# A change to a kernel

A Trainium2 kernel in Tile. Each change is traced through the code before it is run; then its result is given, and at the end why.

## The inputs

From the reference program:

~~~python
D_MODEL = 2048
BATCH = 1
SEQ = 512
DEPTH = 1
D_MIX = D_MODEL
NSA_WIDTH = D_MIX // 2
NSA_HEAD_DIM = 64
NSA_HEADS = NSA_WIDTH // NSA_HEAD_DIM
NSA_KV_HEADS = 4
NSA_GROUP = NSA_HEADS // NSA_KV_HEADS
NSA_KV_WIDTH = NSA_KV_HEADS * NSA_HEAD_DIM
CMP_BLOCK = 32
CMP_STRIDE = 16
CMP_HIDDEN = 4 * NSA_HEAD_DIM
SEL_BLOCK = 64
SEL_TOP = 8
SEL_BONUS = 1.0e4
WINDOW = 512
Q_BLOCK = 128
HGRN_WIDTH = D_MIX - NSA_WIDTH
HGRN_HEAD_DIM = 128
HGRN_HEADS = HGRN_WIDTH // HGRN_HEAD_DIM
HGRN_CHUNK = 64
EPS = 1e-6
NEG_INF = -1e30
IN_SPLITS = [NSA_WIDTH] + [NSA_KV_WIDTH] * 6 + [3 * NSA_HEADS, NSA_WIDTH] + [HGRN_WIDTH] * 4
D_IN = sum(IN_SPLITS)
kernel_name = "hymba_nsa_hgrn2_layer"
_drawn_inputs = setup_inputs
def setup_inputs(seed: int = 0) -> dict:
    key = jax.random.key(seed)
    ks = jax.random.split(key, 16)
    nrm = lambda k, shape, s: jax.random.normal(k, shape, dtype=jnp.float32) * s
    gain = lambda k, shape: 1.0 + nrm(k, shape, 0.02)
    return {
        "x": nrm(ks[0], (BATCH, SEQ, D_MODEL), 1.0),
        "norm_in": gain(ks[1], (DEPTH, D_MODEL)),
        "w_in": nrm(ks[2], (DEPTH, D_MODEL, D_IN), D_MODEL ** -0.5),
        "cmp_pe_k": nrm(ks[3], (DEPTH, CMP_BLOCK, NSA_HEAD_DIM), 0.1),
        "cmp_w1_k": nrm(ks[4], (DEPTH, CMP_BLOCK * NSA_HEAD_DIM, CMP_HIDDEN), (CMP_BLOCK * NSA_HEAD_DIM) ** -0.5),
        "cmp_w2_k": nrm(ks[5], (DEPTH, CMP_HIDDEN, NSA_HEAD_DIM), CMP_HIDDEN ** -0.5),
        "cmp_pe_v": nrm(ks[6], (DEPTH, CMP_BLOCK, NSA_HEAD_DIM), 0.1),
        "cmp_w1_v": nrm(ks[7], (DEPTH, CMP_BLOCK * NSA_HEAD_DIM, CMP_HIDDEN), (CMP_BLOCK * NSA_HEAD_DIM) ** -0.5),
        "cmp_w2_v": nrm(ks[8], (DEPTH, CMP_HIDDEN, NSA_HEAD_DIM), CMP_HIDDEN ** -0.5),
        "lower_bounds": nrm(ks[9], (DEPTH + 1, HGRN_WIDTH), 0.1),
        "nsa_out_norm": gain(ks[10], (DEPTH, NSA_WIDTH)),
        "hgrn_out_norm": gain(ks[11], (DEPTH, HGRN_WIDTH)),
        "w_out": nrm(ks[12], (DEPTH, D_MIX, D_MODEL), D_MIX ** -0.5),
        "final_norm": gain(ks[13], (D_MODEL,)),
    }
def setup_inputs(seed=0):
    import zlib
    import numpy as np
    out = dict(_drawn_inputs(seed))
    spreads = {}
    factors = {'norm_in': 2.769,
     'cmp_pe_k': 8.0,
     'nsa_out_norm': 32.608,
     'hgrn_out_norm': 31.459,
     'final_norm': 7.692,
     'cmp_pe_v': 4.57}
    for name, (base, spread) in spreads.items():
        noise = np.random.default_rng([zlib.crc32(name.encode()), seed]).standard_normal(out[name].shape)
        drawn = base * np.exp(spread * noise) if base else spread * noise
        out[name] = __import__('jax').numpy.asarray(drawn.astype(out[name].dtype))
    for name, factor in factors.items():
        out[name] = (out[name] * factor).astype(out[name].dtype)
    return out
~~~

## The kernel

This version passes the check below.

~~~python
from contextlib import ExitStack
import numpy as np
import concourse.bass as bass
import concourse.tile as tile
from concourse import mybir
from concourse._compat import with_exitstack
from concourse.masks import make_identity
FP32 = mybir.dt.float32
F32R = mybir.dt.float32r
I32 = mybir.dt.int32
AF = mybir.ActivationFunctionType
ALU = mybir.AluOpType
AX = mybir.AxisListType
P = 128
S = 512
D = 2048
NT = S // P
NK = D // P
HEADS = 16
GROUPS = 4
DH = 64
HH = 8
EPS = 1e-6
BIG = 1e30
WCOLS = 1024
WBUF = 10
NSLAB = 38
PJ = 4
AHEAD = 2
FILL = (62, 62.5, 62, 41)
KWB = 4
EVA = "AD"
C_Q, C_KC, C_VC, C_KS, C_VS, C_KW, C_VW, C_GT, C_ZA = 0, 1024, 1280, 1536, 1792, 2048, 2304, 2560, 2608
C_QH, C_FH, C_IH, C_ZH = 3632, 4656, 5680, 6704
@with_exitstack
def hymba_layer(ctx: ExitStack, tc: tile.TileContext, x, norm_in, w_in, pe_k, w1_k, w2_k,
                pe_v, w1_v, w2_v, lower_bounds, nsa_norm, hgrn_norm, w_out, final_norm, out):
    nc = tc.nc
    x2 = x.rearrange("b t d -> (b t) d")
    out2 = out.rearrange("b t d -> (b t) d")
    w_in2 = w_in.rearrange("l d c -> (l d) c")
    w_out2 = w_out.rearrange("l d c -> (l d) c")
    const = ctx.enter_context(tc.tile_pool(name="const", bufs=1))
    big = ctx.enter_context(tc.tile_pool(name="big", bufs=1))
    slab = ctx.enter_context(tc.tile_pool(name="slab", bufs=NSLAB))
    small = ctx.enter_context(tc.tile_pool(name="small", bufs=2))
    psum = ctx.enter_context(tc.tile_pool(name="psum", bufs=1, space=bass.MemoryType.PSUM))
    cnt = [0, 0]
    def nm(s):
        cnt[0] += 1
        return f"{s}_{cnt[0]}"
    def sl(dt=FP32):
        return slab.tile([P, 512], dt, name=nm("s"), tag="s")
    def b8(tag, dt=FP32):
        return big.tile([P, 2048], dt, name=nm(tag), tag=tag, bufs=1)
    def b4(tag, bufs, dt=FP32):
        return big.tile([P, WCOLS], dt, name=nm(tag), tag=tag, bufs=bufs)
    def pj():
        return psum.tile([P, 512], FP32, name=nm("pj"), tag="pj", bufs=PJ)
    def ps_lp():
        return psum.tile([P, 512], FP32, name=nm("lp"), tag="lp", bufs=2)
    def ps_tp():
        return psum.tile([P, 512], FP32, name=nm("tp"), tag="tp", bufs=1)
    def ps_ot():
        return psum.tile([P, 512], FP32, name=nm("ot"), tag="ot", bufs=1)
    def sm(n, tag, dt=FP32, bufs=2):
        return small.tile([P, n], dt, name=nm(tag), tag=tag, bufs=bufs)
    def run(*gens):
        st = [[g, t, 0.0] for g, t in gens]
        while st:
            e = min(st, key=lambda e: e[2] / e[1])
            try:
                c = next(e[0])
                e[2] = max([o[2] / o[1] for o in st if o is not e]) * e[1] + 1e-6 if c is None else e[2] + c
            except StopIteration:
                st.remove(e)
    def chain(*gens):
        for g in gens:
            yield from g
    def upto(gen, cost):
        while cost > 0:
            c = next(gen, None)
            if c is None:
                return
            cost -= c
            yield c
    ident = const.tile([P, P], FP32, name="ident")
    make_identity(nc, ident)
    def rsqrt(ss, n, inv, tag, bufs=2):
        a = sm(n, tag + "a", bufs=bufs)
        nc.vector.tensor_scalar(a, ss, inv, EPS, ALU.mult, ALU.add)
        yi = sm(n, tag + "i", I32, bufs=bufs)
        nc.vector.tensor_scalar(yi, a.bitcast(I32), 1, None, ALU.logical_shift_right)
        nc.vector.tensor_scalar(yi, yi, -1, 0x5F3759DF, ALU.mult, ALU.add)
        y = yi.bitcast(FP32)
        t = sm(n, tag + "t", bufs=bufs)
        for _ in range(3):
            nc.vector.tensor_tensor(t, y, y, ALU.mult)
            nc.vector.tensor_tensor(t, t, a, ALU.mult)
            nc.vector.tensor_scalar(t, t, -0.5, 1.5, ALU.mult, ALU.add)
            nc.vector.tensor_tensor(y, y, t, ALU.mult)
        return y
    warm = const.tile([1, 1], FP32, name="warm")
    nc.vector.memset(warm, 0.0)
    nc.scalar.activation(warm, warm, AF.Exp)
    rows_g = const.tile([16, P], FP32, name="rows_g")
    nc.sync.dma_start(out=rows_g, in_=norm_in.rearrange("l (k d) -> (l k) d", d=P))
    def load_raw(src, k0, kt, c0, c, eng=None):
        raw = b4("w", WBUF)[:, 0:kt * c].rearrange("p (k c) -> p k c", k=kt)
        (eng or nc.sync).dma_start(out=raw, in_=src[k0 * P:(k0 + kt) * P, c0:c0 + c].rearrange("(k p) c -> p k c", p=P))
        return raw
    FIRST = ((0, 2), (2, 2), (4, 4), (8, 4), (12, 4))
    xt, first_w = [], []
    for k0, kt in FIRST:
        cs = slice(k0 * P, (k0 + kt) * P)
        first_w.append(load_raw(w_in2, k0, kt, C_KC, 256))
        if kt == 2:
            w = b4("w", WBUF).rearrange("p (t c) -> p t c", t=NT)
            nc.sync.dma_start(out=w, in_=x2[:, cs].rearrange("(t p) c -> p t c", p=P))
            xt.append([w[:, t, :] for t in range(NT)])
        else:
            xt.append([sl() for _ in range(NT)])
            for t in range(NT):
                nc.sync.dma_start(out=xt[-1][t], in_=x2[t * P:(t + 1) * P, cs])
    rows = const.tile([64, P], FP32, name="rows")
    for r0, src in ((0, lower_bounds.rearrange("l (h d) -> (l h) d", d=P)),
                    (16, pe_k.rearrange("l (u i) d -> (l u) (i d)", i=2)),
                    (32, pe_v.rearrange("l (u i) d -> (l u) (i d)", i=2)),
                    (48, nsa_norm.rearrange("l (h d) -> (l h) d", d=P)),
                    (56, hgrn_norm.rearrange("l (h d) -> (l h) d", d=P))):
        nc.sync.dma_start(out=rows[r0:r0 + src.shape[0], :], in_=src)
    colp = ps_tp()
    nc.tensor.transpose(colp[:, 0:16], rows_g, ident[0:16, 0:16])
    col = const.tile([P, 80], FP32, name="col")
    nc.vector.tensor_copy(col[:, 0:16], colp[:, 0:16])
    hT = [[], []]
    for q in range(4):
        for part, tag in enumerate(("hh", "hl")):
            v = b8(f"{tag}{q}", F32R).rearrange("p (k t) -> p k t", k=4)
            hT[part] += [v[:, k, :] for k in range(4)]
    def split(src_ps, g, hi, lo):
        nc.scalar.mul(hi, src_ps, g)
        nc.vector.scalar_tensor_tensor(lo, src_ps, g, hi.bitcast(FP32), ALU.mult, ALU.subtract)
    def x_turn(c):
        k0, kt = FIRST[c]
        for k in range(kt):
            kk = k0 + k
            tps = (ps_lp, ps_tp, pj, ps_lp, ps_ot, pj)[kk % 6]()
            for t in range(NT):
                nc.tensor.transpose(tps[:, t * P:(t + 1) * P], xt[c][t][:, k * P:(k + 1) * P], ident)
            split(tps, col[:, kk:kk + 1], hT[0][kk], hT[1][kk])
    ss_in = const.tile([P, NT, 5], FP32, name="ss_in")
    def x_squares(c):
        n = FIRST[c][1] * P
        for t in range(NT):
            junk = sl()
            nc.scalar.activation(junk[:, 0:n], xt[c][t], AF.Square, accum_out=ss_in[:, t, c:c + 1])
    rs = const.tile([P, 2, NT], FP32, name="rs")
    rs_bc = const.tile([P, 512], FP32, name="rs_bc")
    def x_norm():
        ss = sm(NT, "ss")
        nc.vector.tensor_reduce(ss, ss_in, AX.X, ALU.add)
        nc.vector.tensor_copy(rs[:, 0, :], rsqrt(ss, NT, 1.0 / D, "rx"))
        nc.vector.tensor_scalar(rs[:, 1, :], rs[:, 0, :], 0.5, None, ALU.mult)
        bp = ps_tp()
        for t in range(NT):
            nc.tensor.transpose(bp[:, t * P:(t + 1) * P], rs[:, 0, t:t + 1].broadcast_to([P, P]), ident)
        nc.scalar.copy(rs_bc, bp)
    lbt = const.tile([P, 4, 8], FP32, name="lbt")
    lbB, lbA = lbt[:, 1], lbt[:, 3]
    def consts():
        colp = ps_tp()
        nc.tensor.transpose(colp[:, 0:64], rows, ident[0:64, 0:64])
        nc.vector.tensor_copy(col[:, 16:80], colp[:, 0:64])
        l0, l1 = col[:, 16:24], col[:, 24:32]
        mx = lbt[:, 0]
        nc.vector.tensor_tensor(mx, l0, l1, ALU.max)
        nc.vector.tensor_tensor(lbt[:, 1], l0, mx, ALU.subtract)
        nc.vector.tensor_tensor(lbt[:, 2], l1, mx, ALU.subtract)
        nc.scalar.activation(lbt[:, 1:3], lbt[:, 1:3], AF.Exp)
        nc.vector.tensor_tensor(lbt[:, 2], lbt[:, 2], lbt[:, 1], ALU.add)
        nc.vector.reciprocal(lbt[:, 2], lbt[:, 2])
        nc.vector.tensor_tensor(lbt[:, 0], lbt[:, 1], lbt[:, 2], ALU.mult)
        nc.vector.tensor_scalar(lbB, lbt[:, 0], -0.5, 0.5, ALU.mult, ALU.add)
        nc.vector.tensor_scalar(lbA, lbt[:, 0], 0.5, 0.5, ALU.mult, ALU.add)
    dist = const.tile([P, 512], FP32, name="dist")
    nc.gpsimd.iota(dist, pattern=[[-1, 512]], base=384, channel_multiplier=1,
                   allow_small_or_imprecise_dtypes=True)
    mbias = const.tile([P, 512], FP32, name="mbias")
    nc.gpsimd.memset(mbias, 0.0)
    nc.gpsimd.affine_select(out=mbias, in_=mbias, pattern=[[-1, 512]], compare_op=ALU.is_ge,
                            fill=BIG, base=384, channel_multiplier=1)
    distc = const.tile([P, NT, 32], FP32, name="distc")
    nc.gpsimd.iota(distc, pattern=[[P, NT], [-16, 32]], base=-31, channel_multiplier=1,
                   allow_small_or_imprecise_dtypes=True)
    maskc = const.tile([P, NT, 32], FP32, name="maskc")
    nc.gpsimd.memset(maskc, 0.0)
    nc.gpsimd.affine_select(out=maskc, in_=maskc, pattern=[[P, NT], [-16, 32]], compare_op=ALU.is_ge,
                            fill=BIG, base=-31, channel_multiplier=1)
    keepc = const.tile([P, NT, 32], FP32, name="keepc")
    nc.gpsimd.memset(keepc, 1.0)
    nc.gpsimd.affine_select(out=keepc, in_=keepc, pattern=[[P, NT], [-16, 32]], compare_op=ALU.is_ge,
                            fill=0.0, base=-31, channel_multiplier=1)
    hmf = [sl(), sl()]
    hmask = const.tile([P, 8, 128], I32, name="hmask")
    for m in hmf:
        nc.gpsimd.memset(m, 1.0)
    def window(v, h, step, lo, width):
        nc.gpsimd.affine_select(out=v, in_=v, pattern=[[0, 2], [-step, P // step], [0, h]], compare_op=ALU.is_ge,
                                fill=0.0, base=-lo, channel_multiplier=1)
        nc.gpsimd.affine_select(out=v, in_=v, pattern=[[0, 2], [step, P // step], [0, h]], compare_op=ALU.is_ge,
                                fill=0.0, base=lo + width - 1, channel_multiplier=-1)
    for mi, (h, step, lo, width) in enumerate([(1, 2, 0, 1), (2, 4, 0, 2), (4, 8, 2, 2), (4, 8, 0, 2),
                                               (8, 16, 0, 8), (16, 32, 8, 8), (16, 32, 0, 8)]):
        v = hmf[mi // 4][:, (mi % 4) * P:(mi % 4 + 1) * P]
        window(v.rearrange("p (j b h) -> p j b h", j=2, h=h), h, step, lo, width)
    for i in range(2):
        nc.gpsimd.tensor_copy(hmask[:, 4 * i:4 * i + 4, :].rearrange("p a b -> p (a b)"), hmf[i])
    def load_w(src, k0, kt, c0, c, wt=None, raw=None):
        if raw is None:
            raw = load_raw(src, k0, kt, c0, c)
        if wt is None:
            wt = (b4("w", WBUF, F32R), b4("w", WBUF, F32R))
        hi, lo = [w[:, 0:kt * c].rearrange("p (k c) -> p k c", k=kt) for w in wt]
        nc.scalar.copy(hi, raw)
        nc.vector.tensor_tensor(lo, raw, hi.bitcast(FP32), ALU.subtract)
        return hi, lo
    def first_proj(acc):
        acc += [pj(), pj()]
        nf = len(FIRST)
        def prepare(c):
            w = load_w(w_in2, FIRST[c][0], FIRST[c][1], C_KC, 256, raw=first_w[c])
            x_turn(c)
            return w
        w = prepare(0)
        for c, (k0, kt) in enumerate(FIRST):
            hi, lo = w
            for j in range(2):
                js = slice(j * P, (j + 1) * P)
                for k in range(kt):
                    kk = k0 + k
                    hh, hl = hT[0][kk], hT[1][kk]
                    nc.tensor.matmul(acc[j], hi[:, k, js], hh, start=kk == 0, stop=False)
                    nc.tensor.matmul(acc[j], hi[:, k, js], hl, start=False, stop=False)
                    nc.tensor.matmul(acc[j], lo[:, k, js], hh, start=False, stop=kk == NK - 1)
                if j == 0:
                    if c + 1 < nf:
                        w = prepare(c + 1)
                    x_squares(c)
    def proj_fm(acc, c0, c):
        n = c // P
        kt = min(8, WCOLS // c)
        acc += [pj() for _ in range(n)]
        mm = 0.215 * 3
        for k0 in range(0, NK, kt):
            hi, lo = load_w(w_in2, k0, kt, c0, c)
            for j in range(n):
                for k in range(kt):
                    kk = k0 + k
                    hh, hl = hT[0][kk], hT[1][kk]
                    wh, wl = hi[:, k, j * P:(j + 1) * P], lo[:, k, j * P:(j + 1) * P]
                    nc.tensor.matmul(acc[j], wh, hh, start=kk == 0, stop=False)
                    nc.tensor.matmul(acc[j], wh, hl, start=False, stop=False)
                    nc.tensor.matmul(acc[j], wl, hh, start=False, stop=kk == NK - 1)
                    if k % 4 == 3 or k == kt - 1:
                        yield mm * (k % 4 + 1)
    def proj_tm(acc, src, aT, c0, c, done=None):
        kt = WCOLS // c
        acc += [pj() for _ in range(NT)]
        mm = 0.215 * 3 * c / 512
        groups = [[(k0, min(kt, NK - k0))] for k0 in range(0, NK, kt)]
        if len(groups) > 2:
            groups[-2:] = [groups[-2] + groups[-1]]
        for gr in groups:
            end = sum(gr[-1])
            while end > len(aT[0]):
                yield None
            ws = [load_w(src, k0, n, c0, c) for k0, n in gr]
            for t in range(NT):
                o = acc[t][:, 0:c]
                for (k0, n), (hi, lo) in zip(gr, ws):
                    for k in range(n):
                        kk = k0 + k
                        ah, al = aT[0][kk][:, t * P:(t + 1) * P], aT[1][kk][:, t * P:(t + 1) * P]
                        nc.tensor.matmul(o, ah, hi[:, k, :], start=kk == 0, stop=False)
                        nc.tensor.matmul(o, al, hi[:, k, :], start=False, stop=False)
                        nc.tensor.matmul(o, ah, lo[:, k, :], start=False, stop=kk == NK - 1)
                if done is not None and end == NK:
                    done(t, acc[t])
                yield mm * (end - gr[0][0])
    kc_hi = const.tile([P, P], F32R, name="kc_hi")
    kc_lo = const.tile([P, P], F32R, name="kc_lo")
    vc_bd = [sl() for _ in range(2)]
    for v in vc_bd:
        nc.gpsimd.memset(v, 0.0)
    def blocks(acc, pcol):
        kv = []
        for j in range(2):
            f = sl()
            nc.vector.tensor_tensor(f, acc[j], rs_bc, ALU.mult)
            e, o = sl(), sl()
            nc.sync.dma_start(out=e[0:64, :], in_=f[0:64, :])
            nc.sync.dma_start(out=e[64:128, 0:511], in_=f[0:64, 1:512])
            nc.sync.dma_start(out=o[0:64, :], in_=f[64:128, :])
            nc.sync.dma_start(out=o[64:128, 0:511], in_=f[64:128, 1:512])
            kv += [e, o]
        blk = [sl() for _ in range(4)]
        for uq in range(4):
            b4_ = blk[uq].rearrange("p (u g n) -> p u g n", u=4, g=4)
            nc.gpsimd.memset(b4_[:, :, :, 31:32], 0.0)
            pe = col[:, pcol + uq * 4:pcol + uq * 4 + 4].unsqueeze(2).broadcast_to([P, 4, 31])
            for g in range(4):
                src = kv[g].rearrange("p (n u two) -> p u n two", u=8, two=2)
                n0 = uq // 2
                sv = src[:, (uq % 2) * 4:(uq % 2) * 4 + 4, n0:n0 + 31, 0]
                nc.vector.tensor_tensor(b4_[:, :, g, 0:31], sv, pe, ALU.add)
        return blk
    def compress(blk, w1, w2, is_k):
        w1h = []
        for u0 in range(0, 16, 4):
            w = b4("w", WBUF).rearrange("p (u c) -> p u c", u=4)
            nc.sync.dma_start(out=w, in_=w1[0, u0 * P:(u0 + 4) * P, :].rearrange("(u p) c -> p u c", p=P))
            w1h.append(w)
            if u0 == 0:
                w2t = sl()[:, 0:256].rearrange("p (f a d) -> p f a d", f=2, a=2)
                for a in range(2 if is_k else 1):
                    nc.sync.dma_start(out=w2t[:, :, a, :], in_=w2[0].rearrange("(f p) d -> p f d", p=P))
                h1p = [ps_lp(), ps_lp()]
            for u in range(u0, u0 + 4):
                for hf in range(2):
                    nc.tensor.matmul(h1p[hf][:, 0:P], w[:, u % 4, hf * P:(hf + 1) * P],
                                     blk[u // 4][:, (u % 4) * P:(u % 4 + 1) * P], start=u == 0, stop=u == 15)
            yield 1.7
        h1 = sl()
        a, b = h1[:, 0:256], h1[:, 256:512]
        for hf in range(2):
            nc.scalar.copy(a[:, hf * P:(hf + 1) * P], h1p[hf][:, 0:P])
        nc.vector.tensor_tensor(b, a, a, ALU.mult)
        nc.vector.tensor_scalar(b, b, 0.044715, 1.0, ALU.mult, ALU.add)
        nc.vector.tensor_tensor(b, b, a, ALU.mult)
        nc.scalar.activation(b, b, AF.Tanh, scale=float(np.sqrt(2.0 / np.pi)))
        nc.vector.scalar_tensor_tensor(b, b, 1.0, a, ALU.add, ALU.mult)
        yield 1.0
        cp = ps_tp()
        if is_k:
            for hf in range(2):
                nc.tensor.matmul(cp[:, 0:P], w2t[:, hf].rearrange("p a d -> p (a d)"), b[:, hf * P:(hf + 1) * P],
                                 start=hf == 0, stop=hf == 1)
            nc.scalar.mul(kc_hi, cp[:, 0:P], 0.5)
            nc.vector.scalar_tensor_tensor(kc_lo, cp[:, 0:P], 0.5, kc_hi.bitcast(FP32), ALU.mult, ALU.subtract)
        else:
            br = [sl(), sl()]
            for hf in range(2):
                nc.scalar.copy(br[hf].rearrange("p (g r n) -> p g r n", g=4, r=4),
                               b[:, hf * P:(hf + 1) * P].rearrange("p (g n) -> p g n", g=4).unsqueeze(2)
                               .broadcast_to([P, 4, 4, 32]))
            yield 0.5
            for g in range(4):
                for hf in range(2):
                    nc.tensor.matmul(cp[:, g * DH:(g + 1) * DH], br[hf][:, g * P:(g + 1) * P], w2t[:, hf, 0, :],
                                     start=hf == 0, stop=hf == 1)
            for r in range(4):
                pr = slice(r * 32, (r + 1) * 32)
                for i in range(2):
                    dst = vc_bd[i].rearrange("p (g c) -> p g c", g=2)[pr, :, r * DH:(r + 1) * DH]
                    src = cp[pr, i * P:(i + 1) * P].rearrange("p (g d) -> p g d", g=2)
                    if i:
                        nc.vector.tensor_scalar(dst, src, 0.5, None, ALU.mult)
                    else:
                        nc.scalar.mul(dst, src, 0.5)
        yield 0.5
    def split_dma(acc_ps, scale, dsts):
        f, hi, lo = sl(), sl(F32R), sl(F32R)
        nc.vector.scalar_tensor_tensor(f, acc_ps, scale, rs_bc, ALU.mult, ALU.mult)
        nc.scalar.copy(hi, f)
        nc.vector.tensor_tensor(lo, f, hi.bitcast(FP32), ALU.subtract)
        for dst, half_, part, half in dsts:
            src = (hi, lo)[part]
            nc.sync.dma_start(out=dst[half_ * 64:half_ * 64 + 64, :].bitcast(FP32),
                              in_=src[half * 64:half * 64 + 64, :].bitcast(FP32))
    kd = [[None, None] for _ in range(GROUPS)]
    q2 = [None] * HEADS
    def make_kd(g2, b):
        acc = []
        yield from proj_fm(acc, (C_KS, C_KW)[b] + g2 * P, P)
        if b == 0:
            t = [sl(F32R) for _ in range(4)]
            v = t
        else:
            t = [small.tile([P, 544], F32R, name=nm("kw"), tag="kw", bufs=KWB) for _ in range(4)]
            v = [a[:, 32:544] for a in t]
            for i in range(4):
                g = 2 * g2 + i // 2
                src = (kc_hi, kc_lo)[i % 2]
                nc.gpsimd.tensor_copy(t[i][:, 0:32], src[:, g * 32:(g + 1) * 32].bitcast(FP32))
        split_dma(acc[0], 1.0, [(v[0], 0, 0, 0), (v[0], 1, 0, 0), (v[1], 0, 1, 0), (v[1], 1, 1, 0),
                                (v[2], 0, 0, 1), (v[2], 1, 0, 1), (v[3], 0, 1, 1), (v[3], 1, 1, 1)])
        kd[2 * g2][b], kd[2 * g2 + 1][b] = t[0:2], t[2:4]
    def make_q(p):
        acc = []
        yield from proj_fm(acc, C_Q + p * P, P)
        qe, qo = sl(F32R), sl(F32R)
        split_dma(acc[0], -DH ** -0.5, [(qe, 0, 0, 0), (qe, 1, 1, 0), (qo, 0, 0, 1), (qo, 1, 1, 1)])
        q2[2 * p], q2[2 * p + 1] = qe, qo
    v_tok = [sl() for _ in range(NT)]
    gates = const.tile([P, NT, 48], FP32, name="gates")
    def vs_done(t, acc):
        nc.scalar.mul(v_tok[t][:, 0:256], acc[:, 0:256], rs[:, 0, t:t + 1])
    def vw_done(t, acc):
        nc.scalar.mul(v_tok[t][:, 256:512], acc[:, 0:256], rs[:, 0, t:t + 1])
        nc.scalar.activation(gates[:, t, :], acc[:, 256:304], AF.Tanh, scale=rs[:, 1, t:t + 1])
        nc.vector.tensor_scalar(gates[:, t, :], gates[:, t, :], 0.5, 0.5, ALU.mult, ALU.add)
    o_nsa = [None] * 8
    ycs = {}
    def slope(h):
        return float(np.float32(2.0 ** (-8.0 * (h + 1) / 16)))
    def head_setup(h):
        g, r = h // 4, h % 4
        if h % 2 == 0:
            o_nsa[h // 2] = sl()
        if r == 0:
            ycs[g] = sl()
        yv = ycs[g].rearrange("p (i r n) -> p i r n", i=4, r=4)[:, :, r, :]
        nc.gpsimd.tensor_scalar(yv, distc, slope(h), None, ALU.mult)
        nc.gpsimd.tensor_tensor(yv, yv, maskc, ALU.add)
        bias = sl()
        nc.vector.scalar_tensor_tensor(bias, dist, slope(h), mbias, ALU.mult, ALU.add)
        return {"h": h, "yv": yv, "bias": bias, "ls": sm(8, "ls", bufs=3), "pt": [[None] * 3 for _ in range(2)]}
    def scores(e, i, b):
        h, yv = e["h"], e["yv"]
        n = (i + 1) * P
        qs = q2[h][:, i * P:(i + 1) * P]
        kh, kl = kd[h // 4][b]
        lp = ps_lp()
        w = 32 if b == 1 and i < 3 else 0
        f = 0 if b == 0 or i < 3 else 32
        nc.tensor.matmul(lp[:, 0:n + w], qs, kh[:, f:f + n + w], start=True, stop=False)
        nc.tensor.matmul(lp[:, 0:n + w], qs, kl[:, f:f + n + w], start=False, stop=True)
        if b == 1 and i == 0:
            q3 = q2[h][:, 3 * P:4 * P]
            nc.tensor.matmul(lp[:, 160:192], q3, kh[:, 0:32], start=True, stop=False)
            nc.tensor.matmul(lp[:, 160:192], q3, kl[:, 0:32], start=False, stop=True)
        y = sl()
        mn = sm(1, "mn", bufs=6)
        nc.vector.tensor_tensor_reduce(out=y[:, 0:n], in0=e["bias"][:, 384 - i * P:512], in1=lp[:, w:w + n],
                                       scale=1.0, scalar=3e38, op0=ALU.add, op1=ALU.min, accum_out=mn)
        if b == 1 and i == 0:
            nc.vector.tensor_tensor(yv[:, 0:4:3, :], yv[:, 0:4:3, :],
                                    lp[:, 0:320].rearrange("p (a c) -> p a c", a=2)[:, :, 0:32], ALU.add)
        elif w:
            nc.vector.tensor_tensor(yv[:, i, :], yv[:, i, :], lp[:, 0:32], ALU.add)
        nc.scalar.activation(y[:, 0:n], y[:, 0:n], AF.Exp, bias=mn, scale=-1.0,
                             accum_out=e["ls"][:, 2 * i + b:2 * i + b + 1])
        return y
    def flip(e, i, b, y):
        n = (i + 1) * P
        pt = e["pt"]
        tps = pj()
        for j in range(i + 1):
            nc.tensor.transpose(tps[:, j * P:(j + 1) * P], y[:, j * P:(j + 1) * P], ident)
        if i % 2 == 0:
            for c in range(1 + i // 2):
                pt[b][i // 2 + c] = sl()
        pa_, pb_, pc_ = pt[b]
        if i == 0:
            parts = [(pa_[:, 0:P], tps[:, 0:P])]
        elif i == 1:
            parts = [(pa_[:, P:3 * P], tps[:, 0:2 * P])]
        else:
            q0 = (i - 2) * P
            parts = [(pb_.rearrange("p (j c) -> p j c", j=2)[:, :, q0:q0 + P],
                      tps[:, 0:2 * P].rearrange("p (j c) -> p j c", j=2)),
                     (pc_[:, q0:q0 + (i - 1) * P], tps[:, 2 * P:n])]
        for dst, src in parts:
            cnt[1] += 1
            if EVA[cnt[1] % len(EVA)] == "A":
                nc.scalar.copy(dst, src)
            else:
                nc.vector.tensor_copy(dst, src)
    def weigh(e, i):
        g = e["h"] // 4
        if i == 1:
            e["ot"] = ps_ot()
            steps = [(0, 0, 0, 2), (1, 0, 2, 1)]
        else:
            steps = [(0, 1, 0, 2), (1, 1, 2, 2), (2, 2, 0, 2), (3, 2, 2, 1)]
        for j, pi, o0, w in steps:
            q0 = (i + 1 - w) * P
            for b in range(2):
                nc.tensor.matmul(e["ot"][b * 64:(b + 1) * 64, q0:(i + 1) * P],
                                 v_tok[j][:, b * 256 + g * DH:b * 256 + (g + 1) * DH],
                                 e["pt"][b][pi][:, o0 * P:(o0 + w) * P], start=j == 0, stop=j == i,
                                 skip_group_check=True)
    def head_out(e):
        h, ls = e["h"], e["ls"]
        ots = sl()
        nc.scalar.copy(ots, e["ot"])
        nc.vector.reciprocal(ls, ls)
        lsv = ls.rearrange("p (i b) -> p i b", b=2)
        nc.vector.tensor_tensor(lsv, lsv, gates[:, :, 3 * h + 1:3 * h + 3], ALU.mult)
        yield 0.1
        otk = ps_tp()
        for i in range(NT):
            nc.tensor.transpose(otk[:, i * P:(i + 1) * P], ots[:, i * P:(i + 1) * P], ident)
        tmp = sl()
        nc.vector.tensor_tensor(tmp.rearrange("p (a d) -> p a d", d=DH), otk.rearrange("p (a d) -> p a d", d=DH),
                                ls.unsqueeze(2).broadcast_to([P, 8, DH]), ALU.mult)
        t4 = tmp.rearrange("p (i b d) -> p i b d", i=4, b=2)
        oc = o_nsa[h // 2].rearrange("p (i r d) -> p i r d", i=4, r=2)[:, :, h % 2, :]
        nc.gpsimd.tensor_tensor(oc, t4[:, :, 0, :], t4[:, :, 1, :], ALU.add)
        yield 0.5
    def attention():
        units = [(h, i, b) for h in range(HEADS) for i in range(NT) for b in range(2)]
        es, ys_, late = {}, {}, []
        def step(gen):
            return next(gen, None)
        for u in range(len(units) + AHEAD):
            if u < len(units):
                h, i, b = units[u]
                while q2[h] is None or kd[h // 4][b] is None:
                    yield None
                if h not in es:
                    es[h] = head_setup(h)
                ys_[u] = scores(es[h], i, b)
                yield (0.24, 0.24, 0.33, 0.44)[i]
            v = u - AHEAD
            if v >= 0:
                h, i, b = units[v]
                flip(es[h], i, b, ys_.pop(v))
                yield 0.11 * (i + 1)
                if late:
                    c = next(late[0], None)
                    if c is None:
                        late.pop(0)
                    else:
                        yield c
                if b == 1 and i % 2 == 1:
                    if i == 3:
                        weigh(es[h], 1)
                        weigh(es[h], 3)
                        yield 2.5
                        late.append(head_out(es.pop(h)))
                        if h % 4 == 3:
                            late.append(attn_cmp(h // 4))
        for g in late:
            yield from g
    def attn_cmp(g):
        yc = ycs[g]
        yv = yc.rearrange("p (i r n) -> p i r n", i=4, r=4)
        y3 = yc.rearrange("p (a n) -> p a n", n=32)
        mn = sm(16, "cmn")
        nc.vector.tensor_reduce(mn, y3, AX.X, ALU.min)
        nc.vector.tensor_tensor(y3, y3, mn.unsqueeze(2).broadcast_to([P, 16, 32]), ALU.subtract)
        nc.scalar.activation(yc, yc, AF.Exp, scale=-1.0)
        nc.vector.tensor_tensor(yv, yv, keepc.unsqueeze(2).broadcast_to([P, 4, 4, 32]), ALU.mult)
        lsum = sm(16, "cls")
        nc.vector.tensor_reduce(lsum, y3, AX.X, ALU.add)
        nc.vector.tensor_scalar(lsum, lsum, 1e-30, None, ALU.max)
        nc.vector.reciprocal(lsum, lsum)
        gc = gates[:, :, 12 * g:12 * g + 12].rearrange("p i (r b) -> p i r b", b=3)
        l4 = lsum.rearrange("p (i r) -> p i r", i=4)
        nc.vector.tensor_tensor(l4, l4, gc[:, :, :, 0], ALU.mult)
        nc.vector.tensor_tensor(y3, y3, lsum.unsqueeze(2).broadcast_to([P, 16, 32]), ALU.mult)
        yield 0.5
        tps = ps_tp()
        for i in range(NT):
            nc.tensor.transpose(tps[:, i * P:(i + 1) * P], yc[:, i * P:(i + 1) * P], ident)
        pct = sl()
        nc.scalar.copy(pct, tps)
        yield 0.5
        vb = vc_bd[g // 2][:, (g % 2) * 256:(g % 2 + 1) * 256]
        for i0 in range(0, NT, 2):
            ocp = ps_tp()
            for i in range(2):
                nc.tensor.matmul(ocp[:, i * 256:(i + 1) * 256], pct[:, (i0 + i) * P:(i0 + i + 1) * P], vb,
                                 start=True, stop=True)
            for pr in range(2):
                oc = o_nsa[2 * g + pr].rearrange("p (i c) -> p i c", i=4)[:, i0:i0 + 2, :]
                nc.vector.tensor_tensor(oc, oc, ocp.rearrange("p (i c) -> p i c", i=2)[:, :, pr * P:(pr + 1) * P],
                                        ALU.add)
            yield 0.9
    o_h = [None] * HH
    def hgrn_head(hh, x0, f, vt):
        k, qp = sl(), sl()
        nc.vector.tensor_scalar(f, f, lbB[:, hh:hh + 1], lbA[:, hh:hh + 1], ALU.mult, ALU.add)
        nc.vector.tensor_scalar(k, f, -1.0, 1.0, ALU.mult, ALU.add)
        for jp in range(2):
            nc.vector.tensor_tensor(qp[:, jp * 256:(jp + 1) * 256].rearrange("p (j t) -> p j t", j=2), x0[jp][:, :, 0:P],
                                    f[:, jp * 256:(jp + 1) * 256].rearrange("p (j t) -> p j t", j=2), ALU.mult)
        tt = sl()
        dg = sl()
        yield 0.2
        lv = {"t": f, "off": 0, "h": 1}
        def tot():
            nb = 512 // lv["h"]
            return lv["t"][:, lv["off"]:lv["off"] + nb].rearrange("p (b two) -> p b two", two=2)
        def halves(a, h, side):
            return a.rearrange("p (b two h) -> p b two h", two=2, h=h)[:, :, side, :]
        def right2(a, jp, h):
            return a[:, jp * 256:(jp + 1) * 256].rearrange("p (j b two h) -> p j b two h",
                                                           j=2, two=2, h=h)[:, :, :, 1, :]
        def bc(col_, h):
            return col_.unsqueeze(2).broadcast_to([P, 256 // h, h])
        def up_q():
            h = lv["h"]
            v = halves(qp, h, 1)
            nc.vector.tensor_tensor(v, v, bc(tot()[:, :, 0], h), ALU.mult)
        def up_k():
            h = lv["h"]
            v = halves(k, h, 0)
            nc.vector.tensor_tensor(v, v, bc(tot()[:, :, 1], h), ALU.mult)
        def up_t():
            h = lv["h"]
            tv = tot()
            nb = 512 // h
            off = 0 if h == 1 else lv["off"] + nb
            nc.vector.tensor_tensor(tt[:, off:off + nb // 2], tv[:, :, 0], tv[:, :, 1], ALU.mult)
            lv.update(t=tt, off=off, h=2 * h)
        def mm192(x, sections):
            for jp in range(2):
                lp = ps_lp()
                for j in range(2):
                    jj = 2 * jp + j
                    nc.tensor.matmul(lp[:, j * 192:(j + 1) * 192], k[:, jj * P:(jj + 1) * P], x[jp][:, j, :],
                                     start=True, stop=True)
                lv3 = lp[:, 0:384].rearrange("p (j c) -> p j c", j=2)
                for c, w, mi, h in sections:
                    src = lv3[:, :, c:c + w]
                    if mi is None:
                        nc.vector.tensor_tensor(dg[:, jp * 256:(jp + 1) * 256].rearrange("p (j t) -> p j t", j=2),
                                                src, ident.unsqueeze(1).broadcast_to([P, 2, P]), ALU.mult)
                    else:
                        nc.vector.copy_predicated(
                            right2(dg, jp, h), hmask[:, mi, :].rearrange("p (j b h) -> p j b h", j=2, h=h),
                            src.rearrange("p j (b h) -> p j b h", h=h))
        for jp in range(2):
            nc.gpsimd.tensor_copy(x0[jp][:, :, P:192].unsqueeze(3), right2(qp, jp, 1))
        mm192(x0, [(0, P, None, 1), (P, 64, 0, 1)])
        yield 1.3
        for mi, h in ((1, 2), (4, 8)):
            while lv["h"] < h:
                up_q()
                up_k()
                up_t()
            x = [sl()[:, 0:384].rearrange("p (j c) -> p j c", j=2) for _ in range(2)]
            for jp in range(2):
                nc.scalar.copy(x[jp][:, :, 0:64].rearrange("p j (b h) -> p j b h", h=h), right2(qp, jp, h))
            up_q()
            tb = tot()[:, :, 1].rearrange("p (j c two) -> p j c two", j=4, two=2)[:, :, :, 0]
            for jp in range(2):
                nc.scalar.copy(x[jp][:, :, 64:128].rearrange("p j (b h) -> p j b h", h=2 * h), right2(qp, jp, 2 * h))
                nc.vector.tensor_tensor(
                    x[jp][:, :, 128:192].rearrange("p j (b h) -> p j b h", h=2 * h), right2(qp, jp, 2 * h),
                    tb[:, 2 * jp:2 * jp + 2, :].unsqueeze(3).broadcast_to([P, 2, 32 // h, 2 * h]), ALU.mult)
            mm192(x, [(0, 64, mi, h), (64, 64, mi + 1, 2 * h), (128, 64, mi + 2, 2 * h)])
            up_k()
            up_t()
            yield 1.3
        while lv["h"] < 32:
            up_q()
            up_k()
            up_t()
        lp = ps_tp()
        for j in range(NT):
            for s in range(2):
                b0 = j * P + s * 64
                nc.tensor.matmul(lp[s * 64:s * 64 + 32, j * 32:(j + 1) * 32], k[:, b0:b0 + 32], qp[:, b0 + 32:b0 + 64],
                                 start=True, stop=True)
        d5 = dg.rearrange("p (j a w) -> p j a w", j=4, w=32)
        for s in range(2):
            nc.scalar.copy(d5[s * 64:s * 64 + 32, :, 2 * s + 1, :],
                           lp[s * 64:s * 64 + 32, 0:P].rearrange("p (j w) -> p j w", j=4))
        up_q()
        up_k()
        up_t()
        lp = ps_tp()
        for j in range(NT):
            nc.tensor.matmul(lp[0:64, j * 64:(j + 1) * 64], k[:, j * P:j * P + 64], qp[:, j * P + 64:j * P + 128],
                             start=True, stop=True)
        nc.vector.tensor_copy(dg.rearrange("p (j t) -> p j t", j=4)[0:64, :, 64:128],
                              lp[0:64, 0:256].rearrange("p (j w) -> p j w", j=4))
        up_q()
        up_k()
        up_t()
        yield 1.2
        off = lv["off"]
        tps = ps_tp()
        for j in range(3):
            nc.tensor.transpose(tps[:, j * P:(j + 1) * P], k[:, j * P:(j + 1) * P], ident)
        kt = sl()
        nc.scalar.copy(kt[:, 0:384], tps[:, 0:384])
        yield 0.6
        def v(j):
            return vt[j][:, (hh % 4) * P:(hh % 4 + 1) * P]
        sp = ps_lp()
        for j in range(3):
            nc.tensor.matmul(sp[:, j * P:(j + 1) * P], kt[:, j * P:(j + 1) * P], v(j), start=True, stop=True)
        st = sl()
        nc.scalar.copy(st[:, 0:P], sp[:, 0:P])
        for j in (1, 2):
            nc.vector.scalar_tensor_tensor(st[:, j * P:(j + 1) * P], st[:, (j - 1) * P:j * P], tt[:, off + j:off + j + 1],
                                           sp[:, j * P:(j + 1) * P], ALU.mult, ALU.add)
        yield 0.7
        op = ps_ot()
        for i in range(NT):
            ob = op[:, i * P:(i + 1) * P]
            nc.tensor.matmul(ob, dg[:, i * P:(i + 1) * P], v(i), start=True, stop=i == 0)
            if i:
                nc.tensor.matmul(ob, qp[:, i * P:(i + 1) * P], st[:, (i - 1) * P:i * P], start=False, stop=True)
        o = sl()
        nc.scalar.copy(o, op)
        o_h[hh] = o
        yield 1.5
    hq, hf_, hv = {}, {}, {}
    def hgrn_v(c):
        hv[c] = [sl() for _ in range(NT)]
        def done(t, acc):
            nc.scalar.mul(hv[c][t], acc, rs[:, 0, t:t + 1])
        yield from proj_tm([], w_in2, hT, C_IH + c * 512, 512, done)
    def hgrn_qf(c):
        hq[c], hf_[c] = [], []
        acc = []
        yield from proj_fm(acc, C_QH + c * 256, 256)
        for a in range(2):
            x0 = [sl()[:, 0:384].rearrange("p (j c) -> p j c", j=2) for _ in range(2)]
            for jp in range(2):
                cs = slice(jp * 256, (jp + 1) * 256)
                nc.vector.tensor_tensor(x0[jp][:, :, 0:P], acc[a][:, cs].rearrange("p (j t) -> p j t", j=2),
                                        rs_bc[:, cs].rearrange("p (j t) -> p j t", j=2), ALU.mult)
            hq[c].append(x0)
        acc = []
        yield from proj_fm(acc, C_FH + c * 256, 256)
        for a in range(2):
            f = sl()
            nc.vector.tensor_tensor(f, acc[a], rs_bc, ALU.mult)
            nc.scalar.activation(f, f, AF.Tanh, scale=0.5)
            hf_[c].append(f)
    mT = [[], []]
    def gate_chunk(zc, o_list, nh, sz):
        nh4 = 4 * nh
        d = P // nh
        ss = sm(4 * nh4, "oss")
        for a, o in enumerate(o_list):
            sq = sl()
            nc.scalar.activation(sq, o, AF.Square)
            nc.vector.tensor_reduce(ss[:, a * nh4:(a + 1) * nh4], sq.rearrange("p (a d) -> p a d", a=nh4),
                                    AX.X, ALU.add)
        yield 1.0
        rstd = rsqrt(ss, 4 * nh4, 1.0 / d, "ro")
        r4 = rstd.rearrange("p (a i r) -> p a i r", a=4, i=4)
        nc.vector.tensor_tensor(r4, r4, rs[:, 1, :].unsqueeze(1).unsqueeze(3).broadcast_to([P, 4, 4, nh]), ALU.mult)
        yield 1.0
        if zc < 2:
            m = [[sl(F32R) for _ in range(4)] for _ in range(2)]
        else:
            m = [[t[:, k * 512:(k + 1) * 512] for k in range(4)]
                 for t in (b8(f"hh{zc - 2}", F32R), b8(f"hl{zc - 2}", F32R))]
        def flip_m(a):
            tps = ps_tp()
            for i in range(NT):
                nc.tensor.transpose(tps[:, i * P:(i + 1) * P], o_list[a][:, i * P:(i + 1) * P], ident)
            c = 64 + 4 * zc + a
            split(tps, col[:, c:c + 1], m[0][a], m[1][a])
            mT[0].append(m[0][a])
            mT[1].append(m[1][a])
        for a, o in enumerate(o_list):
            for i in range(NT):
                for r in range(nh):
                    ow = o[:, i * P + r * d:i * P + (r + 1) * d]
                    nc.vector.scalar_tensor_tensor(ow, ow, rstd[:, a * nh4 + i * nh + r:a * nh4 + i * nh + r + 1],
                                                   sz[i][:, a * P + r * d:a * P + (r + 1) * d], ALU.mult, ALU.mult)
            yield 1.5
            if a:
                flip_m(a - 1)
                yield 0.5
        flip_m(3)
    def z_proj(c0, sz):
        def done(t, acc):
            th = sl()
            nc.scalar.activation(th, acc, AF.Tanh, scale=rs[:, 1, t:t + 1])
            nc.vector.scalar_tensor_tensor(th, th, 1.0, acc, ALU.add, ALU.mult)
            sz.append(th)
        yield from proj_tm([], w_in2, hT, c0, 512, done)
    KC, VC = [], []
    with tc.manual_schedule(engines={mybir.EngineType.PE, mybir.EngineType.Activation, mybir.EngineType.DVE}):
        first_proj(KC)
    consts()
    x_norm()
    kblk = blocks(KC, 32)
    run((proj_fm(VC, C_VC, 256), 1))
    run((proj_tm([], w_in2, hT, C_VS, 256, vs_done), 21), (compress(kblk, w1_k, w2_k, True), 10))
    vblk = blocks(VC, 48)
    run((chain(proj_tm([], w_in2, hT, C_VW, 304, vw_done), make_kd(0, 0), make_kd(0, 1), make_q(0)), 56),
        (compress(vblk, w1_v, w2_v, False), 20))
    fill = [make_q(1), make_q(2), make_kd(1, 0), make_q(3), make_kd(1, 1)] + [make_q(p) for p in range(4, 8)]
    run((attention(), 160), (chain(*fill, hgrn_qf(0)), 135))
    run((hgrn_v(0), 41))
    sz = [[] for _ in range(4)]
    fill = chain(hgrn_qf(1), hgrn_v(1), hgrn_qf(2), hgrn_qf(3), z_proj(C_ZA, sz[0]), z_proj(C_ZA + 512, sz[1]))
    for c, t in enumerate(FILL):
        run((chain(*[hgrn_head(2 * c + a, hq[c][a], hf_[c][a], hv[c // 2]) for a in range(2)]), 17),
            (upto(fill, t), t))
    run((fill, 41), (gate_chunk(0, o_nsa[0:4], 2, sz[0]), 10.5))
    run((z_proj(C_ZH, sz[2]), 41), (gate_chunk(1, o_nsa[4:8], 2, sz[1]), 10.5))
    run((z_proj(C_ZH + 512, sz[3]), 41), (gate_chunk(2, o_h[0:4], 1, sz[2]), 10.5))
    ys = [[None] * 4 for _ in range(NT)]
    yss = const.tile([P, NT, 5], FP32, name="yss")
    fns = []
    def out_done(c):
        def done(t, acc):
            y = sl()
            nc.sync.dma_start(out=y, in_=x2[t * P:(t + 1) * P, c * 512:(c + 1) * 512])
            nc.vector.tensor_tensor(y, y, acc, ALU.add)
            junk = sl()
            nc.scalar.activation(junk, y, AF.Square, accum_out=yss[:, t, c:c + 1])
            nc.gpsimd.tensor_tensor(y, y, fns[c], ALU.mult)
            ys[t][c] = y
        return done
    def last_weights(lo, hi):
        for i in range(lo, hi):
            if i < 4:
                if i % 2 == 0:
                    pair = b8(f"hh{2 + i // 2}", F32R), b8(f"hl{2 + i // 2}", F32R)
                wt = [a[:, (i % 2) * 1024:(i % 2 + 1) * 1024] for a in pair]
            else:
                wt = None
            last_w.append(load_w(w_out2, 2 * i, 2, 1536, 512, wt))
            yield 1.0
    def last_chunk():
        for t in range(NT):
            y, junk = sl(), sl()
            nc.sync.dma_start(out=y, in_=x2[t * P:(t + 1) * P, 1536:2048])
            ys[t][3] = y
            a, pre = sm(3, "la"), sm(1, "lp")
            for h, cs in enumerate((slice(0, 256), slice(256, 512)) if t == NT - 1 else (slice(0, 512),)):
                acc = pj()
                for k in range(NK):
                    ah, al = mT[0][k][:, t * P:(t + 1) * P], mT[1][k][:, t * P:(t + 1) * P]
                    hi, lo = [w[:, k % 2, cs] for w in last_w[k // 2]]
                    nc.tensor.matmul(acc[:, cs], ah, hi, start=k == 0, stop=False)
                    nc.tensor.matmul(acc[:, cs], al, hi, start=False, stop=False)
                    nc.tensor.matmul(acc[:, cs], ah, lo, start=False, stop=k == NK - 1)
                nc.vector.tensor_tensor(y[:, cs], y[:, cs], acc[:, cs], ALU.add)
                nc.scalar.activation(junk[:, cs], y[:, cs], AF.Square, accum_out=yss[:, t, 3 + h:4 + h])
                last = 3 + h
            nc.vector.tensor_reduce(pre, yss[:, t, 0:last], AX.X, ALU.add)
            nc.vector.tensor_scalar(pre, pre, 1.0 / D, EPS, ALU.mult, ALU.add)
            v, g, u = [a[:, i:i + 1] for i in range(3)]
            nc.vector.tensor_scalar(v, yss[:, t, last:last + 1], 1.0 / D, pre, ALU.mult, ALU.add)
            nc.vector.tensor_scalar(g.bitcast(I32), v.bitcast(I32), 1, None, ALU.logical_shift_right)
            nc.vector.tensor_scalar(g.bitcast(I32), g.bitcast(I32), -1, 0x5F3759DF, ALU.mult, ALU.add)
            nc.vector.tensor_scalar(v, v, -0.5, None, ALU.mult)
            for _ in range(3):
                nc.vector.scalar_tensor_tensor(u, g, g, v, ALU.mult, ALU.mult)
                nc.vector.scalar_tensor_tensor(g, u, 1.5, g, ALU.add, ALU.mult)
            for c in (1, 0, 2, 3):
                y = ys[t][c]
                if c == 3:
                    nc.vector.scalar_tensor_tensor(y, y, g, fns[3], ALU.mult, ALU.mult)
                elif c == 1:
                    nc.vector.tensor_scalar(y, y, g, None, ALU.mult)
                else:
                    nc.scalar.mul(y, y, g)
                nc.sync.dma_start(out=out2[t * P:(t + 1) * P, c * 512:(c + 1) * 512], in_=y)
    last_w = []
    for c in range(3):
        f = sl()
        nc.sync.dma_start(out=f, in_=final_norm.unsqueeze(0)[:, c * 512:(c + 1) * 512].partition_broadcast(P))
        fns.append(f)
        p = proj_tm([], w_out2, mT, c * 512, 512, out_done(c))
        if c == 0:
            run((p, 41), (gate_chunk(3, o_h[4:8], 1, sz[3]), 17))
        elif c == 1:
            run((p, 1))
        else:
            f = sl()
            nc.sync.dma_start(out=f, in_=final_norm.unsqueeze(0)[:, 1536:2048].partition_broadcast(P))
            fns.append(f)
            run((p, 41), (last_weights(0, 4), 5))
            run((last_weights(4, 8), 1))
    last_chunk()
_INS = ["x", "norm_in", "w_in", "cmp_pe_k", "cmp_w1_k", "cmp_w2_k", "cmp_pe_v", "cmp_w1_v", "cmp_w2_v",
        "lower_bounds", "nsa_out_norm", "hgrn_out_norm", "w_out", "final_norm"]
_OUTS = [((1, S, D), "float32")]
def kernel(**inputs):
    import concourse.bacc as _bacc
    from concourse.bass_utils import run_bass_kernel_spmd as _run
    nc = _bacc.Bacc("TRN2", target_bir_lowering=False, num_devices=1)
    arrays, args = {}, []
    for name in _INS:
        a = np.ascontiguousarray(inputs[name])
        arrays[f"in_{name}_dram"] = a
        args.append(nc.dram_tensor(f"in_{name}_dram", a.shape, mybir.dt.from_np(a.dtype), kind="ExternalInput").ap())
    for i, (shape, dtype) in enumerate(_OUTS):
        dt = mybir.dt.from_np(np.dtype(dtype))
        args.append(nc.dram_tensor(f"out_{i}_dram", shape, dt, kind="ExternalOutput").ap())
    with tile.TileContext(nc) as tc:
        hymba_layer(tc, *args)
    r = _run(nc, [arrays], core_ids=[0])
    return r.results[0]["out_0_dram"]
~~~

## The check

Each version is built for the chip and then run in the instruction-level simulator with its race detector on. The run must end, and the outputs must be finite and agree with the reference within bounds. A version can fail by a data race, a semaphore race, a deadlock, NaN or inf, wrong values, a read of memory that it has not written, or a refusal by the build. The simulator fills memory that was never written with NaN and refuses most reads of bytes that still belong to an earlier tile. Tile gives a tile its slot at its first write; tiles of one tag take their slots in the order in which the code first writes them, while other ready work may be reordered; a deadlock over slots is found when the kernel is built.

## Change 1, to the kernel above

~~~diff
--- before.py
+++ after.py
@@ -30,6 +30,7 @@
 FILL = (62, 62.5, 62, 41)
 KWB = 4
 EVA = "AD"
+WARM = 6
 C_Q, C_KC, C_VC, C_KS, C_VS, C_KW, C_VW, C_GT, C_ZA = 0, 1024, 1280, 1536, 1792, 2048, 2304, 2560, 2608
 C_QH, C_FH, C_IH, C_ZH = 3632, 4656, 5680, 6704
 @with_exitstack
@@ -101,27 +102,43 @@
             nc.vector.tensor_tensor(y, y, t, ALU.mult)
         return y
     warm = const.tile([1, 1], FP32, name="warm")
+    rs_bc = const.tile([P, 512], FP32, name="rs_bc")
+    nc.vector.memset(rs_bc[:, 0:P], 0.0)
     nc.vector.memset(warm, 0.0)
-    nc.scalar.activation(warm, warm, AF.Exp)
     rows_g = const.tile([16, P], FP32, name="rows_g")
-    nc.sync.dma_start(out=rows_g, in_=norm_in.rearrange("l (k d) -> (l k) d", d=P))
     def load_raw(src, k0, kt, c0, c, eng=None):
         raw = b4("w", WBUF)[:, 0:kt * c].rearrange("p (k c) -> p k c", k=kt)
         (eng or nc.sync).dma_start(out=raw, in_=src[k0 * P:(k0 + kt) * P, c0:c0 + c].rearrange("(k p) c -> p k c", p=P))
         return raw
-    FIRST = ((0, 2), (2, 2), (4, 4), (8, 4), (12, 4))
+    FIRST = ((0, 1), (1, 1), (2, 2), (4, 4), (8, 4), (12, 4))
     xt, first_w = [], []
+    xw, ww = [b4("w", WBUF) for _ in range(2)], b4("w", WBUF)
+    def first_load(k0, kt, eng):
+        if k0 + kt > 4:
+            return load_raw(w_in2, k0, kt, C_KC, 256, eng)
+        raw = ww[:, k0 * 256:(k0 + kt) * 256].rearrange("p (k c) -> p k c", k=kt)
+        eng.dma_start(out=raw, in_=w_in2[k0 * P:(k0 + kt) * P, C_KC:C_KC + 256].rearrange("(k p) c -> p k c", p=P))
+        return raw
     for k0, kt in FIRST:
         cs = slice(k0 * P, (k0 + kt) * P)
-        first_w.append(load_raw(w_in2, k0, kt, C_KC, 256))
-        if kt == 2:
-            w = b4("w", WBUF).rearrange("p (t c) -> p t c", t=NT)
+        if k0 == 0:
+            first_w.append(first_load(k0, kt, nc.scalar))
+        if kt <= 2:
+            w = xw[k0 // 2][:, (k0 % 2) * 512:(k0 % 2) * 512 + NT * kt * P].rearrange("p (t c) -> p t c", t=NT)
             nc.sync.dma_start(out=w, in_=x2[:, cs].rearrange("(t p) c -> p t c", p=P))
             xt.append([w[:, t, :] for t in range(NT)])
         else:
             xt.append([sl() for _ in range(NT)])
             for t in range(NT):
                 nc.sync.dma_start(out=xt[-1][t], in_=x2[t * P:(t + 1) * P, cs])
+        if k0:
+            first_w.append(first_load(k0, kt, nc.scalar if kt <= 2 else nc.sync))
+        else:
+            nc.sync.dma_start(out=rows_g, in_=norm_in.rearrange("l (k d) -> (l k) d", d=P))
+    nc.scalar.activation(warm, warm, AF.Exp)
+    zp = ps_ot()
+    for i in range(WARM):
+        nc.tensor.matmul(zp[:, 0:P], rs_bc[:, 0:P], rs_bc[:, 0:P], start=True, stop=True)
     rows = const.tile([64, P], FP32, name="rows")
     for r0, src in ((0, lower_bounds.rearrange("l (h d) -> (l h) d", d=P)),
                     (16, pe_k.rearrange("l (u i) d -> (l u) (i d)", i=2)),
@@ -149,14 +166,13 @@
             for t in range(NT):
                 nc.tensor.transpose(tps[:, t * P:(t + 1) * P], xt[c][t][:, k * P:(k + 1) * P], ident)
             split(tps, col[:, kk:kk + 1], hT[0][kk], hT[1][kk])
-    ss_in = const.tile([P, NT, 5], FP32, name="ss_in")
+    ss_in = const.tile([P, NT, 6], FP32, name="ss_in")
     def x_squares(c):
         n = FIRST[c][1] * P
         for t in range(NT):
             junk = sl()
             nc.scalar.activation(junk[:, 0:n], xt[c][t], AF.Square, accum_out=ss_in[:, t, c:c + 1])
     rs = const.tile([P, 2, NT], FP32, name="rs")
-    rs_bc = const.tile([P, 512], FP32, name="rs_bc")
     def x_norm():
         ss = sm(NT, "ss")
         nc.vector.tensor_reduce(ss, ss_in, AX.X, ALU.add)
@@ -853,7 +869,7 @@
             for _ in range(3):
                 nc.vector.scalar_tensor_tensor(u, g, g, v, ALU.mult, ALU.mult)
                 nc.vector.scalar_tensor_tensor(g, u, 1.5, g, ALU.add, ALU.mult)
-            for c in (1, 0, 2, 3):
+            for c in (1, 0, 3, 2):
                 y = ys[t][c]
                 if c == 3:
                     nc.vector.scalar_tensor_tensor(y, y, g, fns[3], ALU.mult, ALU.mult)
@@ -861,7 +877,8 @@
                     nc.vector.tensor_scalar(y, y, g, None, ALU.mult)
                 else:
                     nc.scalar.mul(y, y, g)
-                nc.sync.dma_start(out=out2[t * P:(t + 1) * P, c * 512:(c + 1) * 512], in_=y)
+                q = nc.scalar if t == NT - 1 and c == 2 else nc.sync
+                q.dma_start(out=out2[t * P:(t + 1) * P, c * 512:(c + 1) * 512], in_=y)
     last_w = []
     for c in range(3):
         f = sl()
~~~

### Trace

**Step 1. The diff, hunk by hunk.**
- Hunk 1 adds the constant `WARM = 6`.
- Hunk 2, head: `rs_bc` moves up, and VectorE memsets its columns 0:128. The `Exp` warm-up and the `rows_g` DMA move down.
- Hunk 2, loads: `FIRST` becomes six chunks. Tag "w" now gives `xw` (two tiles) and `ww`, filled in parts. Some loads move to the ScalarE queue.
- Hunk 2, tail: six matmuls write `zp`, a tile of PSUM tag "ot", columns 0:128.
- Hunk 3 widens `ss_in` to 6 columns and drops the old `rs_bc` line.
- Hunks 4 and 5 reorder the final loop to `(1, 0, 3, 2)` and send one store from ScalarE.

**Step 2. Does `rs_bc` have a writer before its new reader?** `nc.vector.memset(rs_bc[:, 0:P], 0.0)` writes 128 columns. The matmuls take `rs_bc[:, 0:P]` as both operands, so columns 128:512, still unwritten, are never read there. The later writer is `nc.scalar.copy(rs_bc, bp)`, covering all 512 columns before `blocks` reads them. Tile tracks both the write after the memset and the write after the PE reads. The name is created once. No unwritten byte is read.

**Step 3. Are the six warm matmuls legal?** Both operands are fp32 in SBUF at [128,128], and the output is fp32 in PSUM, 512 bytes of one bank. Each has `start=True, stop=True`, so none needs earlier `has_written` state. Zero times zero gives zero. All are on TensorE, whose matmuls start and complete in program order by the Trainium skill's TensorE page. There is no second engine on the bank, as nothing reads `zp`.

**Step 4. Can `zp` hold its bank against a later user?** Tag "ot" has one slot. The next tile of it comes from `x_turn` when `kk % 6 == 4`, i.e. kk=4 in chunk 3. `zp`'s last accessor is the sixth matmul, which depends only on the memset. It is released then, and kk=4 takes the slot. Columns 0:512 of that tile are written by four transposes before `split` reads them. Nothing circular.

**Step 5. Indices of the split loads.**
- Chunk (0,1): `xw[0][:, 0:512]`, viewed as 4 × 128. `ww[:, 0:256]`, viewed as 1 × 256.
- Chunk (1,1): `xw[0][:, 512:1024]`. `ww[:, 256:512]`.
- Chunk (2,2): `xw[1][:, 0:1024]`, viewed as 4 × 256. `ww[:, 512:1024]`, viewed as 2 × 256. Here `k0 + kt > 4` is false (4 > 4), so the packed path is taken.
- Chunk (4,4): 8 > 4, so `load_raw` fills 1024 columns. Its x comes in four slabs of 512. Chunks 8 and 12 are the same.

All regions are disjoint, in bounds, and match `cs`. The chunk sizes total 1+1+2+4+4+4 = 16 = NK.

**Step 6. Do `first_w[c]` and `xt[c]` still align?** Chunk 0 appends its weight before its x, and the others after. Each list gets exactly one entry per iteration, so index c refers to chunk c in both. The view passed as `raw` has kt × 256 columns, matching `hi` and `lo` in `load_w`: 256 columns for kt=1.

**Step 7. Slots of tag "w", ten in all.** First writes run `ww`, `xw[0]`, `xw[1]`, r3, r4, r5: six. `prepare(0)` takes hi0, lo0 (8), and `prepare(1)` takes hi1, lo1 (10). Can hi2 find a slot under the manual schedule? The code order is: c=0 j=0 matmuls, `prepare(1)`, `x_squares(0)`, c=0 j=1 matmuls, c=1 j=0 matmuls, `prepare(2)`. Both readers of hi0/lo0 precede `prepare(2)`, so two slots return. That suffices even though `xw[0]` is still held for `x_squares(1)` and `ww` for `load_w` of chunk 2. At `prepare(3)`, after c=2 j=0, hi1/lo1, `ww` and `xw[0]` are all free. At `prepare(5)`, hi3/lo3, r3 and `xw[1]` are also done. Every wait points backward in program order.

**Step 8. PSUM in `first_proj`.** acc[0] is first written at c=0 j=0, after kk=0 (lp). kk=1 (tp) follows, then acc[1] at c=0 j=1. kk=2 (pj) and kk=3 (lp) are in `prepare(2)`. Four pj slots hold two accumulators and two transients. `start=kk == 0` fires once per accumulator and `stop` at kk=15 in chunk 5. Between them other tiles use other banks, so no `first_mm` clears these bits.

**Step 9. Slabs.** xt slabs are 12, as before. `hmf` adds 2 and `vc_bd` 2, so 16 are held. The 24 `junk` tiles each have one ScalarE writer and then free, within 38 slots.

**Step 10. `ss_in`.** `x_squares(c)` runs for c = 0..5 and writes column c for all four t. `tensor_reduce` over 6 columns therefore reads only written data, and the sum is the same apart from rounding. An index 5 into the old width would have overrun; the hunk widens it. Growth is 16 bytes.

**Step 11. Moved head instructions.** `rows_g` is loaded in the `else` branch at k0=0, before the transpose of `rows_g` in the code, so the dependency is recorded. The `Exp` on `warm` still follows its memset. The three ScalarE loads are plain fp32 copies, allowed on HWDGE by the Trainium skill's DMA page. Completion across SP and ACT queues is not ordered, but `load_w` and the transposes wait on the tracked DMA writes. `xw[0]` and `ww` are tracked as tiles with several writers, so a reader sees its own region's DMA.

**Step 12. The tail.** With order 1, 0, 3, 2, each c scales its own `ys[t][c]` with `g` and stores it to its own 512 columns of `out2`. No c reads another's. For t=3, c=2, `nc.scalar.mul` is followed by a ScalarE DMA of the same y. Queue order alone would not prove the bytes had landed, and Tile places the wait because y is written then read. The output regions are disjoint.

**Step 13. Weighing.** No certain fault was found. The riskiest new access is chunk 2's hi2/lo2 taking slots while `ww` and `xw[0]` are still held. It is closed by the c=0 `j=1` matmuls coming before `prepare(2)`. A small residue remains in how the builder treats the never-read `zp`, where no printed line shows a refusal. The forecast is that the version passes.

Verdict before the run: it passes the check (chance of passing: 90 in 100).

### Result

The version passed the check. It also gave the right result on a Trainium2 chip.

## Why change 1 passed

A near version deadlocked:

~~~text
DeadlockException: Deadlock detected!
Tile w_43_206 (needed by I-208, InstTensorTensor from kernel.py::235) is waiting for a slot of tag 'w' of pool 'big' (bufs=10); all of that tag's slots are held by w_11_101, w_16_111, w_1_80, w_21_121, w_2_82, w_3_85, w_42_205, w_4_87, w_5_89, w_6_91.
If the tiles on a line above must be live at the same time, raise bufs= for their tag or give some of them another tag.
  line 907, in kernel: with tile.TileContext(nc) as tc:
~~~

From that version to this one:

~~~diff
--- before.py
+++ after.py
@@ -113,10 +113,17 @@
     FIRST = ((0, 1), (1, 1), (2, 2), (4, 4), (8, 4), (12, 4))
     xt, first_w = [], []
+    xw, ww = [b4("w", WBUF) for _ in range(2)], b4("w", WBUF)
+    def first_load(k0, kt, eng):
+        if k0 + kt > 4:
+            return load_raw(w_in2, k0, kt, C_KC, 256, eng)
+        raw = ww[:, k0 * 256:(k0 + kt) * 256].rearrange("p (k c) -> p k c", k=kt)
+        eng.dma_start(out=raw, in_=w_in2[k0 * P:(k0 + kt) * P, C_KC:C_KC + 256].rearrange("(k p) c -> p k c", p=P))
+        return raw
     for k0, kt in FIRST:
         cs = slice(k0 * P, (k0 + kt) * P)
         if k0 == 0:
-            first_w.append(load_raw(w_in2, k0, kt, C_KC, 256, nc.scalar))
+            first_w.append(first_load(k0, kt, nc.scalar))
         if kt <= 2:
-            w = b4("w", WBUF)[:, 0:NT * kt * P].rearrange("p (t c) -> p t c", t=NT)
+            w = xw[k0 // 2][:, (k0 % 2) * 512:(k0 % 2) * 512 + NT * kt * P].rearrange("p (t c) -> p t c", t=NT)
             nc.sync.dma_start(out=w, in_=x2[:, cs].rearrange("(t p) c -> p t c", p=P))
             xt.append([w[:, t, :] for t in range(NT)])
@@ -126,5 +133,5 @@
                 nc.sync.dma_start(out=xt[-1][t], in_=x2[t * P:(t + 1) * P, cs])
         if k0:
-            first_w.append(load_raw(w_in2, k0, kt, C_KC, 256, nc.scalar if kt <= 2 else nc.sync))
+            first_w.append(first_load(k0, kt, nc.scalar if kt <= 2 else nc.sync))
         else:
             nc.sync.dma_start(out=rows_g, in_=norm_in.rearrange("l (k d) -> (l k) d", d=P))
~~~

The tightest place is pool tag "w", with ten slots. In the near version each load of weights and each packed x load took its own tile. The early "w" tiles were six weight loads plus three x loads, nine in all. `prepare(0)` then needs two more: `hi` takes the tenth, and `lo` waits. The message matches: ten holders, and `w_43_206` wanted by a TensorTensor, likely `nc.vector.tensor_tensor(lo, raw, hi.bitcast(FP32), ALU.subtract)` with `w_42_205` as `hi`. No matmul can free `hi` until `lo` exists, and the other raw tiles wait for later chunks.

This version makes `xw, ww = [b4("w", WBUF) for _ in range(2)], b4("w", WBUF)` and puts chunks 0 to 2 inside them. With three later raw weight tiles, six are held. `prepare(0)` makes eight and `prepare(1)` ten. Before `prepare(2)` both j passes of chunk 0 have been issued, so its `hi` and `lo` slots come back. The ten-slot limit comes from the code and the message. The older kernel fitted because five weight and two x tiles made seven, nine with `prepare(0)`, and chunk 0's raw tile comes back after `load_w`, so `prepare(1)` makes ten; chunk 0's x tile is held until `x_squares(0)`, and its hi and lo tiles come back before `prepare(2)`.

The trace in hindsight. The forecast was right. Step 7 decided it: six early tiles, eight after `prepare(0)`, ten after `prepare(1)`, and two slots back before `prepare(2)`. The recount agrees, and the near version's nine plus one holders confirm that this tag was the real limit. Step 11 rested on Tile tracking several DMA writers of one tile, and step 13 left a doubt over the never-read `zp`; the result settles both for this build, and the chip run gave the right values. The Trainium skill's PSUM page supports the warm matmuls through the `first_mm` flag.

To carry over. When early loads are split into more chunks, count the tiles of their tag held before the first compute step, then add the hi and lo tiles that step needs before anything can be released. Packing chunks into shared tiles lowers that count but keeps each shared tile until its last chunk is read.
